# A change to a kernel

A Trainium2 kernel in raw Bass. Each change is traced through the code before it is run; then its result is given, and at the end why.

## The inputs

From the reference program:

~~~python
D_MODEL = 1024
BATCH = 1
SEQ = 128
DEPTH = 2
DEC_BATCH = 1
DEC_SEQ = 256
PAST_LEN = 128
GRID_W = 64
N_EVEN = (DEPTH + 1) // 2
N_ODD = DEPTH // 2
H_A = 4
DK_A = D_MODEL // 16
DV_A = D_MODEL // 8
GK_RANK = 16
GATE_TEMP = 16.0
H_B = 4
DK_B = D_MODEL // 16
DV_B = D_MODEL // 8
CHUNK = 64
REC_SIZES = (H_A * DK_A, H_A * DK_A, H_A * DV_A, H_A * DV_A, H_B * DK_B, H_B * DK_B, H_B * DV_B, H_B * DV_B, 2 * GK_RANK, 4 * H_B)
REC_IN = sum(REC_SIZES)
REC_OUT = H_A * DV_A + H_B * DV_B
HY_ORDER = 2
HY_EMB = 33
HY_BANDS = (HY_EMB - 1) // 2
HY_FFN = 64
HY_TARGET = 1e-2
HY_FAST_PCT = 0.3
HY_SLOW_PCT = 1.5
HY_MAX_DECAY = abs(math.log(HY_TARGET)) / HY_FAST_PCT
HY_MIN_DECAY = abs(math.log(HY_TARGET)) / HY_SLOW_PCT
N_GROUPS = 4
EXP_PER_GROUP = 4
N_EXPERTS = N_GROUPS * EXP_PER_GROUP
TOP_K = 2
D_EXPERT = D_MODEL // 2
N_MOD = 6
POS_THETA = 10000.0
EPS = 1e-6
kernel_name = 'hybrid_prefix_diffusion_gla_mlstm_hyena_hmoe'
~~~

The reference program's inputs, by name, type and shape:

~~~text
x_prompt: float32 [1, 128, 1024]
x_sample: float32 [1, 256, 1024]
state_gla: float32 [1, 1, 2, 4, 64, 128]
state_mlstm_c: float32 [1, 1, 2, 4, 64, 128]
state_mlstm_n: float32 [1, 1, 2, 4, 64]
state_mlstm_m: float32 [1, 1, 2, 4]
c: float32 [1, 1024]
c_ctx: float32 [1024]
norm1_w: float32 [2, 1024]
norm2_w: float32 [2, 1024]
norm_f_w: float32 [1024]
ada_w: float32 [2, 1024, 6144]
ada_b: float32 [2, 6144]
rec_w_in: float32 [1, 1024, 3120]
gla_gk_w: float32 [1, 2, 16, 256]
gla_gk_b: float32 [1, 2, 256]
mlstm_gate_b: float32 [1, 2, 2, 4]
gla_norm_w: float32 [1, 128]
mlstm_norm_w: float32 [1, 128]
rec_w_out: float32 [1, 1024, 1024]
hy_w_in: float32 [1, 1024, 3072]
hy_conv_w: float32 [1, 3, 3072]
hy_f_w1: float32 [1, 33, 64]
hy_f_b1: float32 [1, 64]
hy_f_freq1: float32 [1, 64]
hy_f_w2: float32 [1, 64, 64]
hy_f_b2: float32 [1, 64]
hy_f_freq2: float32 [1, 64]
hy_f_w3: float32 [1, 64, 4096]
hy_f_bias: float32 [1, 2, 1024]
hy_w_out: float32 [1, 1024, 1024]
moe_w_group: float32 [2, 1024, 4]
moe_b_group: float32 [2, 4]
moe_w_router: float32 [2, 1024, 16]
moe_b_router: float32 [2, 16]
moe_w_gate: float32 [2, 16, 1024, 512]
moe_w_up: float32 [2, 16, 1024, 512]
moe_w_down: float32 [2, 16, 512, 1024]
~~~

## The kernel

This version passes the check below. Parts that the changes do not touch are left out, as marked.

~~~python
import math
from contextlib import ExitStack
import numpy as np
import concourse.bass as bass
from concourse import mybir
F32 = mybir.dt.float32
U32 = mybir.dt.uint32
I32 = mybir.dt.int32
ALU = mybir.AluOpType
ACT = mybir.ActivationFunctionType
AX = mybir.AxisListType
P = 128
D = 1024
DC = D // P
LP, LS = 128, 256
T = LP + LS
NT = T // P
SEQS = [(0, LP), (LP, T)]
H = 4
DK, DV = 64, 128
# ... lines 21 to 23 left out
NE = NG * EPG
# ... lines 25 to 30 left out
CAPS = [CAP if r is None or r < HALF else CAP2 for r in RANK_AT]
BASES = [p * CAP if r is None else FIXED * CAP + r * CAP - max(r - HALF, 0) * (CAP - CAP2) for p, r in enumerate(RANK_AT)]
# ... lines 33 to 40 left out
RING = 6
SLOT = 4096
# ... lines 43 to 67 left out
        return np.linspace(np.float32(a), np.float32(b), n, dtype=np.float32)
# ... lines 69 to 86 left out
def build(nc, A, O):
    ctx = ExitStack()
    with ctx:
# ... lines 90 to 92 left out
        def S(name):
            if name not in semaphores:
                semaphores[name] = ctx.enter_context(nc.semaphore(name))
            return semaphores[name]
        ring = sb("ring", [P, RING, SLOT])
        xT = sb("xT", [P, DC, T])
        uT = sb("uT", [P, DC, T])
        tc_ = sb("tab_common", [P, 3 * P + NT + 4 + NE])
        ident, strict, iota = tc_[:, 0:P], tc_[:, P:2 * P], tc_[:, 2 * P:3 * P]
# ... lines 102 to 116 left out
        WORK = 19716
        work = sb("work", [P, WORK])
# ... lines 119 to 123 left out
        class Arena:
            def __init__(self):
                self.at, self.high = 0, 0
            def get(self, n, high=False, parts=P):
                if high:
                    a, self.high = self.high, self.high + n
                    assert self.high <= 2 * SLOT, self.high
                    return ring[0:parts, 4:6, :].rearrange("p a b -> p (a b)")[:, a:a + n]
                a, self.at = self.at, self.at + n
                assert self.at <= WORK, self.at
                return work[0:parts, a:a + n]
# ... lines 135 to 137 left out
        def claim(key, bank=None, keep=()):
            if bank is None:
# ... lines 140 to 290 left out
        slot_uses = [0] * RING
# ... lines 292 to 294 left out
        def add_load(key, slot, src, last, wait=None):
            slot_uses[slot] += 1
            loads[key] = (slot, slot_uses[slot], 0)
            order.append(("load", slot, src, last, wait))
        def ada_src(l, j):
            pair, two = j // 4, j % 4
            return A["ada_w"][l].rearrange("(k p) n -> p k n", p=P)[:, 2 * two:2 * two + 2, pair * 2048:(pair + 1) * 2048]
        def add_ada(l, j, slot):
            last = ("adam", l, j // 4) if j % 4 == 3 else ("ada_halves", 3 * ADA_PAIRS.index((l, j // 4)) + j % 4 + 1)
            add_load(("ada", l, j), slot, ada_src(l, j), last)
        def add_rec(n, slot):
            j, last = REC_ORDER[n]
            add_load(("rec", j), slot, cols(A["rec_w_in"][0], j), last)
        REC_ORDER = [(0, ("qka", 3)), (3, ("qkb", 3)), (1, ("va", 2)), (4, ("vb", 2)), (2, ("ra", 2)), (5, ("ob", 2))]
        for j in range(4):
            add_ada(0, j, j)
        for n, slot in enumerate((4, 5, 0, 1)):
            add_rec(n, slot)
        for j in range(4, 12):
            add_ada(0, j, 2 + j % 2)
        for j in range(4, 6):
            add_ada(1, j, 2 + j % 2)
        add_rec(4, 0)
        for j in range(6, 8):
            add_ada(1, j, 2 + j % 2)
        add_rec(5, 1)
        for j, slot in zip((0, 1, 2, 3, 8, 9, 10, 11), (2, 3, 0, 1) * 2):
            add_ada(1, j, slot)
        for j in range(2):
            add_load(("ro", j), 2 + j, cols(A["rec_w_out"][0], j), ("ro", 4 * j + 3))
# ... lines 325 to 331 stand in the diff
        HIN_SLOT = (3, 4, 1, 2, 3, 4)
        add_load("w3", 0, A["hy_f_w3"][0], ("filt", 3, NT - 1, 1))
        ahead = {0: order[-1:], 1: []}
        del order[-1:]
        for j in range(6):
            add_load(("hin", j), HIN_SLOT[j], cols(A["hy_w_in"][0], j), ("z", 4 * j + 3))
        for j in range(2):
            add_load(("ho", j), 2 - 2 * j, cols(A["hy_w_out"][0], j), ("ho", 4 * j + 3))
        moe_base[1] = list(slot_uses)
        add_moe(1)
        def loaded(eng, key):
            slot, use, _ = loads[key]
            eng.wait_ge(S(f"slot{slot}_loaded"), 16 * use)
            return ring[:, slot, :]
        def moe_src(l, kind, e):
            if kind < 2:
                w = (A["moe_w_gate"], A["moe_w_up"])[kind]
                return w[l, e].rearrange("(p k) n -> p k n", p=P)
            return A["moe_w_down"][l, e].rearrange("(k p) n -> p k n", p=P)
        adar = work[:, 18800:18800 + 512]
        a = Arena()
        x_in = a.get(NT * D).rearrange("p (j d) -> p j d", j=NT)
        pos_in = a.get(2 * D).rearrange("p (j d) -> p j d", j=2)
        vrows = a.get(3 * P).rearrange("p (a b) -> p a b", a=3)
        a = Arena()
        sq = a.get(DC * T).rearrange("p (k t) -> p k t", k=DC)
        a.at = 0
        B_ = a.get(4 * T).rearrange("p (m t) -> p m t", m=4)
# ... lines 360 to 396 left out
        kw = hm_.get(8 * DK, high=True).rearrange("p (c n) -> p c n", c=8)
        shw_in = hm_.get(DC * 4 * (NG + NE), high=True).rearrange("p (k a c) -> p k a c", k=DC, a=4)
        hs = gt.rearrange("p m t -> p (m t)").rearrange("p (j n) -> p j n", j=NT)
        osq = B_.rearrange("p m t -> p (m t)").rearrange("p (j n) -> p j n", j=NT)
        a = Arena()
        msq = a.get(DC * T).rearrange("p (k t) -> p k t", k=DC)
        a.at = 0
        stage = a.get(2 * NT * D)
        utok = a.get(NT * D).rearrange("p (j d) -> p j d", j=NT)
        ug = a.get(2 * D).rearrange("p (u d) -> p u d", u=2)
        a.at = 18436
        lg = a.get(NT * 20).rearrange("p (j c) -> p j c", j=NT)
        R4 = [a.get(NT * 4).rearrange("p (j c) -> p j c", j=NT) for _ in range(12)]
        R1 = [a.get(NT) for _ in range(10)]
        R5 = [a.get(NT * 5).rearrange("p (j c) -> p j c", j=NT) for _ in range(2)]
        R16 = [a.get(NT * 16).rearrange("p (j c) -> p j c", j=NT) for _ in range(4)]
        mask4, pos4 = (a.get(4 * NE).rearrange("p (j c) -> p j c", j=4) for _ in range(2))
        ridx = a.get(NT * 2).bitcast(U32).rearrange("p (j c) -> p j c", j=NT)
        cmax = a.get(2)
        rts = a.get(2 * P, parts=96)
        oh0 = a.get(NT * CAP).rearrange("p (j s) -> p j s", j=NT)
        a.at = 3840
        diag = a.get(2 * D).rearrange("p (v m n) -> p v m n", v=2, m=DC)
        a.at = 9216
        shift_bc = a.get(2 * D).rearrange("p (v d) -> p v d", v=2)
        a.at = 3072
        wrm = a.get(2 * DC * 32).rearrange("p (v k c) -> p v k c", v=2, k=DC)
        rkey, small, base, step_ = (a.get(NE) for _ in range(4))
# ... lines 425 to 432 stand in the diff
        sg = b.get(2 * P).rearrange("p (u n) -> p u n", u=2)
        hh = b.get(2 * P).rearrange("p (u n) -> p u n", u=2)
        hT = b.get(2 * P).rearrange("p (u n) -> p u n", u=2)
        ysb = b.get(2 * NTILE * 256).rearrange("p (u i n) -> p u i n", u=2, i=NTILE)
        assert b.at <= 2 * NT * D
        b = Arena()
        xov = b.get(D).rearrange("p (k s) -> p k s", k=DC)
        sov = b.get(DE)
        hov = b.get(DE)
        hovT = b.get(DE)
        yov = b.get(D)
        assert b.at <= 2 * NT * D
        x_out = utok
        x_tok = work[:, 12288:12288 + NT * D].rearrange("p (j d) -> p j d", j=NT)
        gate_bc = work[:, 15360:15360 + 2 * D].rearrange("p (v d) -> p v d", v=2)
        nf_bc = work[:, 17408:17408 + D]
        mix_w = uT[:, 0:2, :].rearrange("p k t -> p (k t)").rearrange("p (q n) -> p q n", q=2 * NT)
        spent = xT.rearrange("p k t -> p (k t)").rearrange("p (j d) -> p j d", j=NT)
        cmb = work[:, 0:2 * NT * D].rearrange("p (c j d) -> p c j d", c=2, j=NT)
        a = Arena()
        hsq = work[:, 2 * NT * D:3 * NT * D].rearrange("p (k t) -> p k t", k=DC)
        v_tok = a.get(NT * D).rearrange("p (j d) -> p j d", j=NT)
        x1_tok = a.get(NT * D).rearrange("p (j d) -> p j d", j=NT)
        x2T = a.get(DC * T).rearrange("p (k t) -> p k t", k=DC)
        hpm = a.get(6 * 512).rearrange("p (j s n) -> p j s n", j=NT, s=2)
        thy = a.get(14 * P)
        dcy = a.get(NT * D).rearrange("p (j n) -> p j n", j=NT)
        embT = a.get(T, parts=33)
        h1T = a.get(T, parts=64)
        h2T = a.get(T, parts=65)
        fprm = a.get(4, parts=64)
        hw1 = a.get(64, parts=33)
        hw2 = a.get(64, parts=64)
        assert a.at == 18436
        zall = a.get(2 * T)
        zc = zall.rearrange("p (u t) -> p u t", u=2)
        srt = zall[0:64, :].rearrange("p (u t) -> p u t", u=2)
        Kf = [ring[:, slot, 0:6 * 512].rearrange("p (q n) -> p q n", q=6) for slot in (5, 1)]
        Fo = ring[:, 1, 3072:4096].rearrange("p (r n) -> p r n", r=2)
        Fs = ring[:, 3, 0:2048].rearrange("p (g r n) -> p g r n", g=2, r=2)
        Pr = ring[:, 3, 2048:4096].rearrange("p (g r n) -> p g r n", g=2, r=2)
        Pi = ring[:, 4, 0:2048].rearrange("p (g r n) -> p g r n", g=2, r=2)
        Yp = ring[:, 4, 2048:3072].rearrange("p (r n) -> p r n", r=2)
        Yq = ring[:, 4, 3072:4096].rearrange("p (r n) -> p r n", r=2)
        def col(i):
            return vecT[:, i:i + 1]
        def mod(l, part, m, v):
            return ada[:, l, part * DC + m, v:v + 1]
# ... lines 481 to 491 left out
        def add_shift(eng, name, m):
            l, part = MODV[name]
            eng.wait_ge(S("xn"), UMODS.index(name) * DC + m + 1)
            for q, (a0, a1) in enumerate(SEQS):
                out, src, b_ = uT[:, m, a0:a1], squares[name][:, m, a0:a1], mod(l, part, m, q)
                ins = eng.activation(out, src, ACT.Identity, bias=b_)
# ... lines 498 to 508 left out
        def _(sp):
            slot_last = [None] * RING
            def load(item):
                _, slot, src, last, _ = item
                if isinstance(slot_last[slot], tuple) and slot_last[slot][0] == "ada_halves":
                    sp.wait_ge(S("ada_halves"), slot_last[slot][1])
                elif isinstance(slot_last[slot], int):
                    p = NE - 2 + slot // 3
                    full(sp, (slot_last[slot], p, "GU", TILES[p] - 1))
                elif slot_last[slot] is not None:
                    full(sp, slot_last[slot])
                if src.shape[0] == P:
                    dst = ring[:, slot, :].rearrange("p (k n) -> p k n", k=src.shape[1])
                else:
                    dst = ring[0:src.shape[0], slot, :]
                sp.dma_start(dst, src).then_inc(S(f"slot{slot}_loaded"), 16)
                slot_last[slot] = last
            def moe_loads(l):
                def load_part(kind, e, u):
                    k = 8 if kind < 2 else 4
                    sp.dma_start(ring[:, 3 * u + kind, :].rearrange("p (k n) -> p k n", k=k),
                                 moe_src(l, kind, e)).then_inc(S(f"slot{3 * u + kind}_loaded"), 16)
                def store(p):
                    u, n = p % 2, TILES[p]
                    for i in range(n):
                        evacuated(sp, (l, p, "Y", i))
                    dst = y_dram[BASES[p]:BASES[p] + CAPS[p], :].rearrange("(i t) (q n) -> q t i n", t=32, q=4)
                    for q in range(4):
                        sp.dma_start(dst[q], ysb[32 * q:32 * q + 32, u, 0:n, :]).then_inc(S(f"y{u}_stored"), 16)
                def expert_at(p):
                    if RANK_AT[p] is None:
                        return p
                    return sp.value_load(turns[0:1, RANK_AT[p]:RANK_AT[p] + 1], min_val=FIXED, max_val=NE - 1)
# ... lines 542 to 562 stand in the diff
                            full(sp, ("num", NT - 1, 1, 1))
                            full(sp, "shw")
                            sp.wait_ge(S("states_stored"), 16 * 14)
                        elif slot < 4 and slot_last[slot][0] == "ada_halves":
                            sp.wait_ge(S("ada_halves"), slot_last[slot][1])
                        elif slot < 4:
# ... lines 569 to 583 stand in the diff
                for slot in (0, 1, 3, 4):
                    slot_last[slot] = l
                for item in ahead[l]:
                    load(item)
                    for n in range(4):
                        sp.dma_start(ring[64:65, 0, n * D:(n + 1) * D], A["hy_f_bias"][0, n // 2:n // 2 + 1, :]).then_inc(S("w3_row_loaded"), 16)
                store(NE - 2)
                store(NE - 1)
                overflow_sp(l)
                for j in range(NT):
                    sp.wait_ge(S(f"token_rows_{j}"), 32 * (l + 1))
            def overflow_sp(l):
                sp.wait_ge(S("overflow_flag"), l + 1)
                over = sp.value_load(flag[0:1, 0:1], min_val=0, max_val=T + CAP - CAP2)
                with sp.If(over > CAP):
                    sp.nop().then_inc(S(f"over{l}_y_stored"), 16)
                    sp.wait_ge(S(f"over{l}_x_ready"), 1)
                    for c in range(OVF):
                        with sp.Fori(0, NE) as e:
                            n = e + NE * c
                            sp.wait_ge(S(f"over{l}_y_stored"), 16 * n + 16)
                            sp.dma_start(ug[:, 0, :], x_dram[ROWS:, :].rearrange("(e s) d -> e s d", s=P)[e + c * NE]).then_inc(S(f"over{l}_rows"), 16)
                            for kind in range(3):
                                k = 8 if kind < 2 else 4
                                sp.dma_start(ring[:, 1 + kind, :].rearrange("p (k n) -> p k n", k=k),
                                             moe_src(l, kind, e)).then_inc(S(f"over{l}_loaded"), 16)
                            sp.wait_ge(S(f"over{l}_y"), n + 1)
                            sp.dma_start(y_dram[ROWS:, :].rearrange("(e s) d -> e s d", s=P)[e + c * NE],
# ... lines 612 to 630 left out
        def _(pool):
# ... lines 632 to 642 left out
            base = w_in.shape[2] - 16
            pool.dma_start(wg[:, :, 0:32], w_in[:, :, base - 32:base]).then_inc(S("wg_loaded"), 16)
            for q in range(4):
                typ, d = q // 2, q % 2
                pool.dma_start(wg[:, :, 32 + 32 * q:36 + 32 * q],
                               w_in[:, :, base + 8 * d + 4 * typ:base + 8 * d + 4 * typ + 4]).then_inc(S("wg_loaded"), 16)
# ... lines 649 to 708 left out
            for dst, src in (
# ... lines 710 to 714 left out
            ):
                pool.dma_start(dst, src).then_inc(S("hy_small_loaded"), 16)
# ... lines 717 to 733 left out
            def moe(l):
# ... lines 735 to 743 left out
                for p in range(1, NE):
# ... lines 745 to 747 left out
                    pool.dma_start(ug[0:n, u, :], x_dram[BASES[p]:BASES[p] + n, :]).then_inc(S(f"rows{u}_loaded"), 16)
# ... lines 749 to 799 left out
        def _(act):
# ... lines 801 to 806 left out
            for dst, src in (
# ... lines 808 to 815 left out
            ):
                act.dma_start(dst, src).then_inc(S("vec_rows_loaded"), 16)
# ... lines 818 to 834 left out
            for j in range(NT):
                full(act, ("x", j, 0))
                free(act.copy(xT[:, 0:4, j * P:(j + 1) * P], bank(("x", j, 0))[:].rearrange("p (n t) -> p n t", n=4)), ("x", j, 0))
            def square_part(name, m):
                x_ready(act, name, m)
                act.activation(squares[name][:, m, :], xT[:, m, :], ACT.Square).then_inc(S("squares"), 1)
# ... lines 841 to 918 left out
            def mixed(j, hf):
                full(act, ("mixT", j, hf))
                free(act.copy(uT[:, 4 * hf:4 * hf + 4, j * P:(j + 1) * P], bank(("mixT", j, hf))[:].rearrange("p (n t) -> p n t", n=4)), ("mixT", j, hf))
# ... lines 922 to 949 left out
            def first_rows(j):
                act.wait_ge(S(f"token_rows_{j}"), 32)
                act.activation(cmb[:, 0, j, :], cmb[:, 0, j, :], ACT.Copy, scale=R1[4][:, j:j + 1]).then_inc(S("y_first"), 1)
            def moe(l):
# ... lines 954 to 962 left out
                act.activation(R1[8], bank(("rtt", l))[:, 96:192].rearrange("p (j c) -> p j c", j=NT)[:, :, 0], ACT.Sqrt,
# ... lines 964 to 966 left out
                for j in range(NT):
                    for hf in range(2):
# ... lines 969 to 971 left out
                        free(act.activation(dst, bank(key)[:].rearrange("p (m r k) -> p m r k", m=4, k=DC), ACT.Copy,
                                            scale=R1[6][:, j:j + 1]), key)
# ... lines 974 to 1036 left out
            for j in range(NT):
                for hf in range(2):
                    evacuated(act, ("yT", 0, j, hf))
                    c, t = slice(4 * hf, 4 * hf + 4), slice(j * P, (j + 1) * P)
                    act.activation(hsq[:, c, t], xT[:, c, t], ACT.Square).then_inc(S("squares"), 1)
# ... lines 1042 to 1044 left out
            for q, (a0, a1) in enumerate(SEQS):
                for m in range(DC):
                    act.wait_ge(S("xn"), (1 + q) * DC + m + 1)
                    ins = act.activation(uT[:, m, a0:a1], hsq[:, m, a0:a1], ACT.Identity, bias=mod(1, 0, m, q))
# ... lines 1049 to 1069 left out
            for j in range(NT):
                act.wait_ge(S("final_rows"), j + 2)
                chain(act.activation(spent[:, j, :], x_tok[:, j, :], ACT.Square, accum_out=R1[6][:, j:j + 1]))
                act.activation(R1[8][:, j:j + 1], R1[6][:, j:j + 1], ACT.Sqrt, bias=eps[:, 0:1],
                               scale=1.0 / D).then_inc(S("head_rms"), 1)
        @block.vector
        def _(v):
# ... lines 1077 to 1086 left out
            for j in range(NT):
                full(v, ("x", j, 1))
                free(v.tensor_copy(xT[:, 4:8, j * P:(j + 1) * P], bank(("x", j, 1))[:].rearrange("p (n t) -> p n t", n=4)), ("x", j, 1))
# ... lines 1090 to 1109 left out
            def modulate_hy():
                gains("hy")
                for j in range(NT):
                    evacuated(v, ("ss", "hy", j))
                    chain(v.reciprocal(rstd[:, j * P:(j + 1) * P], rstd[:, j * P:(j + 1) * P]))
                    if j != 1:
                        q = min(j, 1)
                        a0, a1 = SEQS[q]
                        for m in range(DC):
                            v.scalar_tensor_tensor(hsq[:, m, a0:a1], xT[:, m, a0:a1], mA[:, m, q:q + 1], rstd[:, a0:a1],
                                                   ALU.mult, ALU.mult).then_inc(S("xn"), 1)
            def residual(key, m, l, part):
                full(v, key)
                for q, (a0, a1) in enumerate(SEQS):
                    ins = v.scalar_tensor_tensor(xT[:, m, a0:a1], bank(key)[:, a0:a1], mod(l, part, m, q),
                                                 xT[:, m, a0:a1], ALU.mult, ALU.add)
# ... lines 1126 to 1128 left out
            for m in range(DC):
                v.tensor_tensor(sq[:, m, :], xT[:, m, :], rstd[:], ALU.mult).then_inc(S("xn"), 1)
# ... lines 1131 to 1133 left out
            for m in range(DC):
                for q, (a0, a1) in enumerate(SEQS):
                    ins = v.tensor_scalar(uT[:, m, a0:a1], sq[:, m, a0:a1], mA[:, m, q:q + 1], mod(0, 0, m, q), ALU.mult, ALU.add)
# ... lines 1137 to 1164 left out
            for m in range(4):
                for a0, a1 in SEQS:
                    src, dst = B_[:, m, a0:a1], gt[:, m, a0:a1]
                    if m >= 2:
                        src, dst = src[:, ::-1], dst[:, ::-1]
                    ins = v.tensor_tensor_scan(dst, bc(ones[:, 0:1], [P, a1 - a0]), src, 0.0, ALU.mult, ALU.add)
# ... lines 1171 to 1192 left out
            def scans(src, dst, op, init):
                for d in range(2):
                    for q, (a0, a1) in enumerate(SEQS):
                        r = slice(32 * d, 32 * d + 4)
                        s_, d_ = g36[r, src, a0:a1], g36[r, dst, a0:a1]
# ... lines 1198 to 1273 left out
            for j in range(NT):
                for d in range(2):
                    for hp in range(2):
# ... lines 1277 to 1282 left out
                        for hh_ in range(2):
                            dst = hs[:, j, (2 * hp + hh_) * DV:(2 * hp + hh_ + 1) * DV]
                            src = bank(key)[:, hh_ * 129:hh_ * 129 + DV]
                            if d == 0:
                                ins = v.tensor_scalar(dst, src, den[:, hh_:hh_ + 1], None, ALU.mult)
                            else:
                                ins = v.scalar_tensor_tensor(dst, src, den[:, hh_:hh_ + 1], dst, ALU.mult, ALU.add)
# ... lines 1290 to 1321 left out
            def route_weights(l):
# ... lines 1323 to 1331 left out
                for q in range(2):
                    ins = v.tensor_tensor(diag[:, q, :, :], bc(ident.unsqueeze(1), [P, DC, P]), bc(mA[:, :, q:q + 1], [P, DC, P]), ALU.mult)
# ... lines 1334 to 1336 left out
            free(v.tensor_copy(uT[:, 4:8, 2 * P:], bank(last)[:].rearrange("p (n t) -> p n t", n=4)), last)
# ... lines 1338 to 1352 left out
            def filter_weights(st):
# ... lines 1354 to 1357 left out
                row, mn, pl_ = ring[64:65, 0, plus:plus + 512], ring[0:64, 0, minus:minus + 512], ring[0:64, 0, plus:plus + 512]
                free(v.tensor_tensor(row, row, bank(("hb", st))[64:65, :], ALU.subtract), ("hb", st))
                chain(v.tensor_tensor(mn, mn, pl_, ALU.subtract))
                v.scalar_tensor_tensor(pl_, pl_, 2.0, mn, ALU.mult, ALU.add).then_inc(S("filter_weights"), 1)
            def filters(st):
                c = STAGES[st][0]
                v.wait_ge(S("decay_loaded"), 16)
                if st:
                    full(v, ("K", st - 1, K_ORDER[st - 1][5]))
                for j in range(NT):
                    for kind in range(2):
                        key = ("filt", st, j, kind)
                        full(v, key)
                        free(v.tensor_tensor(hpm[:, j, kind, :], bank(key)[:], dcy[:, j, c * 512:(c + 1) * 512], ALU.mult), key)
            def first_of(out, vals, tmp, top):
                chain(v.tensor_reduce(top, vals, AX.X, ALU.max))
                chain(v.tensor_tensor(tmp, vals, bc(top.unsqueeze(2), [P, NT, 4]), ALU.is_equal))
                chain(v.tensor_tensor(tmp, tmp, bc(w4.unsqueeze(1), [P, NT, 4]), ALU.mult))
                chain(v.tensor_reduce(R1[9], tmp, AX.X, ALU.max))
                chain(v.tensor_tensor(out, tmp, bc(R1[9].unsqueeze(2), [P, NT, 4]), ALU.is_equal))
            def final_rows():
                ms, rms_, r = R1[6], R1[8], R1[7]
                def scaled(j):
                    v.wait_ge(S("head_rms"), NT + j + 1)
                    chain(v.reciprocal(r[:, j:j + 1], rms_[:, j:j + 1]))
                    v.scalar_tensor_tensor(x_out[:, j, :], x_tok[:, j, :], r[:, j:j + 1], nf_bc, ALU.mult, ALU.mult).then_inc(S("out_rows"), 1)
                v.wait_ge(S("mod_rows_ready"), 6)
                v.wait_ge(S("mod_rows_loaded"), 112)
                for n in range(2 * NT):
                    evacuated(v, ("xk", n))
                for j in range(NT):
                    for hf in range(2):
                        key, half = ("cb", 1, j, hf), slice(hf * 512, (hf + 1) * 512)
                        full(v, key)
                        free(v.tensor_tensor(x_out[:, j, half], bank(key)[:], gate_bc[:, min(j, 1), half], ALU.mult), key)
                        evacuated(v, key)
                        ins = v.tensor_tensor(x_tok[:, j, half], x_tok[:, j, half], x_out[:, j, half], ALU.add)
                    ins.then_inc(S("final_rows"), 1)
                    if j:
                        scaled(j - 1)
                scaled(NT - 1)
            def moe(l):
                if l == 0:
                    v.wait_ge(S("mod_rows_stored"), 96)
                for n, key in enumerate((("rt", l), ("rs", l))):
                    full(v, key)
                    free(v.tensor_copy(rts[:, n * P:(n + 1) * P], bank(key)[0:96, 0:P]), key)
                v.wait_ge(S("token_rms"), l + 1)
                v.reciprocal(R1[6], R1[8]).then_inc(S("token_rstd"), 1)
                v.wait_ge(S("token_rstd"), l + 1)
                logits = bank(("rtt", l))[:, 0:96].rearrange("p (j c) -> p j c", j=NT)[:, :, 0:NG + NE]
                free(v.tensor_tensor(lg, logits, bc(R1[6].unsqueeze(2), [P, NT, NG + NE]), ALU.mult), ("rtt", l))
                evacuated(v, ("rtt", l))
                chain(v.tensor_tensor(lg, lg, route_c[:, l, :, :], ALU.add))
                goh, tmp, ein, oh1, oh2, e2, gin, gmsk, t4 = R4[:9]
                gmax, m1, m2, esum, w1, w2 = R1[:6]
                o1, o2, t16, rows = R16
                mask, pl = mask4[:, 0:NT, :], pos4[:, 0:NT, :]
                v.memset(mask4[:, NT, :], 0.0)
                v.memset(small, 0.0)
                v.memset(base[:, 0:1], 0.0)
                for p in range(1, FIXED):
                    v.memset(base[:, p:p + 1], float(BASES[p]))
# ... lines 1421 to 1458 left out
                v.tensor_scalar(base[:, FIXED:], rank, float(CAP), float(FIXED * CAP), ALU.mult, ALU.add)
                chain(v.tensor_scalar(late, rank, -float(HALF), 0.0, ALU.add, ALU.max))
                chain(v.scalar_tensor_tensor(base[:, FIXED:], late, -float(CAP - CAP2), base[:, FIXED:], ALU.mult, ALU.add))
                chain(v.tensor_tensor(step_, small, base, ALU.subtract))
                chain(v.tensor_tensor(step_, step_, obase, ALU.add))
                chain(v.tensor_tensor(rows, pl, bc(base.unsqueeze(1), [P, NT, NE]), ALU.add))
                chain(v.tensor_tensor(pl, pl, bc(small.unsqueeze(1), [P, NT, NE]), ALU.add))
                chain(v.scalar_tensor_tensor(t16, pl, float(CAP), bc(step_.unsqueeze(1), [P, NT, NE]), ALU.is_ge, ALU.mult))
                chain(v.tensor_tensor(rows, rows, t16, ALU.add))
                for c in range(1, OVF):
                    chain(v.tensor_scalar(t16, pl, float(CAP + c * P), float(NE * P - P), ALU.is_ge, ALU.mult))
                    chain(v.tensor_tensor(rows, rows, t16, ALU.add))
                for q, oh in ((0, o1), (1, o2)):
                    chain(v.tensor_tensor(t16, rows, oh, ALU.mult))
                    chain(v.tensor_reduce(R1[7 + q], t16, AX.X, ALU.add))
                    ins = v.tensor_copy(ridx[:, :, q:q + 1], R1[7 + q].unsqueeze(2))
                    if q == 0:
                        chain(ins)
                ins.then_inc(S("rows_known"), 1)
                v.wait_ge(S("exp_out"), l + 1)
                chain(v.tensor_reduce(esum, R5[1][:, :, 0:4], AX.X, ALU.add))
                e5 = R5[1][:, :, 4:5]
                chain(v.tensor_scalar(w1.unsqueeze(2), e5, 1.0, None, ALU.add))
                chain(v.tensor_tensor(w1, w1, esum, ALU.mult))
                chain(v.reciprocal(w1, w1))
                chain(v.tensor_tensor(w2.unsqueeze(2), w1.unsqueeze(2), e5, ALU.mult))
                rank0, expert = bc(rank[0:1].unsqueeze(1), [1, RANKS, RANKS]), bc(iota[0:1, FIXED:NE].unsqueeze(1), [1, RANKS, RANKS])
                chain(v.tensor_tensor(above[0:1], rank0, bc(iota[0:1, 0:RANKS].unsqueeze(2), [1, RANKS, RANKS]), ALU.is_equal))
                chain(v.tensor_tensor(above[0:1], above[0:1], expert, ALU.mult))
                chain(v.tensor_reduce(rank[0:1], above[0:1], AX.X, ALU.add))
                v.tensor_copy(turns[0:1], rank[0:1]).then_inc(S("turns_known"), 1)
                chain(v.tensor_tensor(cnt, cnt, small, ALU.add))
                chain(v.tensor_reduce(cmax[:, 0:1], cnt, AX.X, ALU.max))
                v.tensor_copy(flag, cmax[:, 0:1]).then_inc(S("overflow_flag"), 1)
                if l == 1:
                    for j in range(NT):
                        v.tensor_scalar(mix_w[:, 2 * j, :], ident, w1[:, j:j + 1], None, ALU.mult)
                        ins = v.tensor_scalar(mix_w[:, 2 * j + 1, :], ident, w2[:, j:j + 1], None, ALU.mult)
                    ins.then_inc(S("final_rows"), 1)
                def rows_in(p):
                    full(v, (l, p, "X", 1))
                    free(v.tensor_copy(xg[:, p % 2, 4:8, 0:CAPS[p]],
                                       bank((l, p, "X", 1))[:, 0:4 * CAP].rearrange("p (k s) -> p k s", k=4)[:, :, 0:CAPS[p]]), (l, p, "X", 1))
                def hidden(p, i):
                    par = (FIRST[p] + i) % 2
                    full(v, (l, p, "GU", i))
                    v.wait_ge(S("silu_out"), l * ALL_TILES + FIRST[p] + i + 1)
                    free(v.tensor_tensor(hh[:, par, :], bank((l, p, "GU", i))[:, P:2 * P], sg[:, par, :], ALU.mult), (l, p, "GU", i))
                def hidden_t(p, i):
                    full(v, (l, p, "HT", i))
                    free(v.tensor_copy(hT[:, (FIRST[p] + i) % 2, :], bank((l, p, "HT", i))[:, 0:P]), (l, p, "HT", i))
                hidden(0, 0)
                hidden(0, 1)
                hidden_t(0, 0)
                hidden(0, 2)
                hidden_t(0, 1)
                rows_in(1)
                for p in range(1, NE):
                    for i in range(TILES[p]):
                        if i:
                            hidden_t(p, i - 1)
                        else:
                            hidden_t(p - 1, TILES[p - 1] - 1)
                        hidden(p, i)
                        if i == 1 and p < NE - 1:
                            rows_in(p + 1)
                hidden_t(NE - 1, TILES[NE - 1] - 1)
                if l == 0:
                    filter_weights(0)
                v.wait_ge(S("overflow_flag"), l + 1)
# ... lines 1529 to 1547 left out
                else:
                    final_rows()
                    return
                def combined(j):
                    v.wait_ge(S(f"token_rows_{j}"), 32)
                    v.wait_ge(S("y_first"), j + 1)
                    v.scalar_tensor_tensor(cmb[:, 0, j, :], cmb[:, 1, j, :], w2[:, j:j + 1], cmb[:, 0, j, :],
                                           ALU.mult, ALU.add).then_inc(S("y_sum"), 1)
                def add_rows(j):
                    for hf in range(2):
                        key = ("yT", l, j, hf)
                        full(v, key)
                        for n in range(4):
                            m = 4 * hf + n
                            x = xT[:, m, j * P:(j + 1) * P]
# ... lines 1563 to 1574 left out
            for m in range(3 * DC):
                dst = zc[:, m % 2, :] if m < 2 * DC else x2T[:, m - 2 * DC, :]
                src = bank(("z", m))
                full(v, ("z", m))
                v.wait_ge(S("conv_mid"), m + 1)
                for tap, so, do in ((0, 0, 1), (2, 1, 0)):
                    w = col(V_CONV + tap * 3 * DC + m)
                    for a0, a1 in SEQS:
                        n = a1 - a0 - 1
                        ins = v.scalar_tensor_tensor(dst[:, a0 + do:a0 + do + n], src[:, a0 + so:a0 + so + n], w,
# ... lines 1585 to 1596 left out
            for st, (c, od) in enumerate(STAGES):
# ... lines 1598 to 1618 left out
                for q in ((1, 2, 0) if od == 0 else range(4)):
# ... lines 1620 to 1624 left out
                    else:
                        m = 4 * c + q
                        v.tensor_tensor(uT[:, m, 0:P], x2T[:, m, 0:P], bank(key)[:, 0:P], ALU.mult)
                        free(v.tensor_tensor(uT[:, m, P:T].rearrange("p (t h) -> p h t", h=2), x2T[:, m, P:T].rearrange("p (t h) -> p h t", h=2),
# ... lines 1629 to 1634 left out
        def _(pe):
            def transposes(key, blocks):
                opened(pe, key)
                for at, src in blocks:
                    p, n = src.shape
                    ins = pe.transpose(bank(key)[0:n, at:at + p], src, ident[0:p, 0:p])
# ... lines 1641 to 1680 left out
            def route_part(l, m):
# ... lines 1682 to 1688 left out
                for j in range(NT):
                    ins = pe.matmul(bank(key)[32 * j:32 * j + 32, 0:P], wrm[:, min(j, 1), m, :], xT[:, m, j * P:(j + 1) * P],
# ... lines 1691 to 1702 left out
            def wide(key, w, rows=P, fresh=None):
                opened(pe, key)
                for k in range(DC):
                    if fresh is not None:
                        u_ready(pe, fresh, k)
                    ins = pe.matmul(bank(key)[0:rows, 0:T], w(k), uT[:, k, :], start=(k == 0), stop=(k == DC - 1))
# ... lines 1709 to 1745 left out
            for name, jb in (("va", 1), ("vb", 4), ("ra", 2), ("ob", 5)):
                w = loaded(pe, ("rec", jb)).rearrange("p (k n) -> p k n", k=DC)
                for j in range(NT):
                    key = (name, j)
                    opened(pe, key)
                    done(accumulate(key, bank(key)[:], [(uT[:, k, j * P:(j + 1) * P], w[:, k, :]) for k in range(DC)]), key)
# ... lines 1752 to 1824 left out
            for h in range(H):
# ... lines 1826 to 1834 left out
                for d in range(2):
# ... lines 1836 to 1838 left out
                    done(pe.matmul(bank(key)[:, 0:T], bc(ident[0:36, r:r + 1], [36, P]), g36[:, 5, :], start=True, stop=True), key)
# ... lines 1840 to 1906 left out
            w3 = ring[:, 0, :]
# ... lines 1908 to 1934 left out
            def moe(l):
                key = ("rtt", l)
                opened(pe, key)
                for n in range(2):
                    evacuated(pe, (("rt", "rs")[n], l))
                    ins = pe.transpose(bank(key)[:, n * 96:(n + 1) * 96], rts[:, n * P:(n + 1) * P], ident[0:96, 0:96])
                done(ins, key)
                for j in range(NT):
                    for hf in range(2):
                        key = ("xt", l, j, hf)
                        opened(pe, key)
                        for n in range(4):
                            m = 4 * hf + n
                            ins = pe.matmul(bank(key)[:, n * P:(n + 1) * P], xT[:, m, j * P:(j + 1) * P], diag[:, min(j, 1), m, :],
# ... lines 1949 to 1958 left out
                base = moe_base[l]
                def rows_t(p, h):
                    u, n_ = p % 2, CAPS[p]
                    key = (l, p, "X", h)
                    if h == 0:
                        pe.wait_ge(S(f"rows{u}_loaded"), 16 * (l * (NE // 2 - 1 + u) + p // 2 + u))
                    opened(pe, key)
                    for n in range(4):
                        k = 4 * h + n
                        ins = pe.transpose(bank(key)[:, n * CAP:n * CAP + n_], ug[0:n_, u, k * P:(k + 1) * P], ident[0:n_, 0:n_])
                    done(ins, key)
                def gate_up(p, i, half):
                    u = p % 2
                    key = (l, p, "GU", i)
                    if half == 0:
                        if i == 0:
                            for h in range(2):
                                evacuated(pe, (l, p, "X", h))
                            for n in range(3 * u, 3 * u + 2):
                                pe.wait_ge(S(f"slot{n}_loaded"), 16 * (base[n] + 1 + p // 2))
                        opened(pe, key)
                    for k in range(4 * half, 4 * half + 4):
                        for q in range(4):
                            at = k * DE + q * P
                            ins = pe.matmul(bank(key)[32 * q:32 * q + 32, 0:2 * P].rearrange("p (a n) -> p a n", a=2),
                                            xg[:, u, k, 32 * i:32 * i + 32], ring[:, 3 * u:3 * u + 2, at:at + P],
                                            start=(k == 0), stop=(k == DC - 1))
                    if half == 1:
                        done(ins, key)
                def hidden_t(p, i):
                    key = (l, p, "HT", i)
                    opened(pe, key)
                    evacuated(pe, (l, p, "GU", i))
# ... lines 1992 to 2007 stand in the diff
                pe.wait_ge(S("first_slots"), l + 1)
                for h in range(2):
                    opened(pe, (l, 0, "X", h))
                for n, j in enumerate(BY_ROWS):
                    pe.wait_ge(S("u_rows"), NT * l + n + 1)
                    for h in range(2):
                        key = (l, 0, "X", h)
                        for q in range(4):
                            k = 4 * h + q
                            ins = pe.matmul(bank(key)[:, q * CAP:(q + 1) * CAP], utok[:, j, k * P:(k + 1) * P], oh0[:, j, :],
                                            start=(n == 0 and q == 0), stop=(n == NT - 1 and q == 3))
                        if n == NT - 1:
                            done(ins, key)
                def both_halves(p, i):
                    gate_up(p, i, 0)
                    gate_up(p, i, 1)
                both_halves(0, 0)
                both_halves(0, 1)
                hidden_t(0, 0)
                both_halves(0, 2)
                hidden_t(0, 1)
                down(0, 0)
                down(0, 1)
                rows_t(1, 0)
                rows_t(1, 1)
                for p in range(1, NE):
                    for i in range(TILES[p]):
                        late = (p, i - 1) if i else (p - 1, TILES[p - 1] - 1)
# ... lines 2036 to 2041 left out
                        if i == 1 and l == 1 and p in KEEP_AT:
                            n = KEEP_AT.index(p)
                            j = n // 2
                            transposes(("xk", n), [(m * P, xT[:, 4 * (n % 2) + m, j * P:(j + 1) * P]) for m in range(4)])
# ... lines 2046 to 2053 left out
                with pe.If(over > CAP):
                    for i in range(TILES[NE - 1]):
                        evacuated(pe, (l, NE - 1, "Y", i))
                    with pe.Fori(0, NE * OVF) as n:
                        pe.wait_ge(S(f"over{l}_rows"), 16 * n + 16)
                        for k in range(DC):
                            ins = pe.transpose(ps[k // 4][:, (k % 4) * P:(k % 4 + 1) * P], ug[:, 0, k * P:(k + 1) * P], ident)
                        ins.then_inc(S(f"over{l}_x"), 1)
                        pe.wait_ge(S(f"over{l}_xcopy"), 2 * n + 2)
                        for kind in range(2):
                            pe.wait_ge(S(f"over{l}_loaded"), 48 * n + 48)
                            w = ring[:, 1 + kind, :].rearrange("p (k n) -> p k n", k=DC)
# ... lines 2066 to 2068 left out
                        for k in range(4):
                            ins = pe.transpose(ps[4][:, k * P:(k + 1) * P], hov[:, k * P:(k + 1) * P], ident)
                        ins.then_inc(S(f"over{l}_ht"), 1)
                        pe.wait_ge(S(f"over{l}_hT"), n + 1)
                        w = ring[:, 3, :].rearrange("p (k n) -> p k n", k=4)
# ... lines 2074 to 2108 left out
                if l == 1:
                    pe.wait_ge(S("final_rows"), 1)
                    for j in range(NT):
                        pe.wait_ge(S(f"token_rows_{j}"), 32 * (l + 1))
                        for hf in range(2):
                            key = ("cb", l, j, hf)
                            opened(pe, key)
                            done(accumulate(key, bank(key)[:], [(mix_w[:, 2 * j + c, :], cmb[:, c, j, hf * 512:(hf + 1) * 512]) for c in range(2)]), key)
# ... lines 2117 to 2162 left out
            def project_out(m, ks):
                w = ring[:, loads[("ho", m // 4)][0], :].rearrange("p (k n) -> p k n", k=DC)
                for k in ks:
                    ins = pe.matmul(bank(("ho", m))[:, 0:T], w[:, k, (m % 4) * P:(m % 4 + 1) * P], uT[:, k, :],
# ... lines 2167 to 2210 left out
~~~

## The check

Each version is built for the chip and then run in the instruction-level simulator with its race detector on. The run must end, and the outputs must be finite and agree with the reference within bounds. A version can fail by a data race, a semaphore race, a deadlock, NaN or inf, wrong values, a read of memory that it has not written, or a refusal by the build. The simulator fills memory that was never written with NaN and refuses most reads of bytes that still belong to an earlier tile. The race detector takes semaphore waits and drains, with what follows from them, as order. Queue order serves between TensorE's matmuls and transposes, except in the row-tile case below; on another engine it does not order a compute instruction's write after an earlier compute instruction's read, whatever the distance. It also counts as data races, when nothing orders them, two engines on one PSUM bank and 32-partition quadrant, reads included; two matmuls from different row tiles of one tiling mode into one bank and quadrant; and two Pool instructions in which different Q7 cores both read or both write the same 16 partitions, the cores being counted from each operand's start partition. A wait on an engine's compute instruction covers its earlier compute instructions. Most reads of SBUF or PSUM bytes last written under another tensor's name are refused, padding included.

## Change 1, to the kernel above

~~~diff
--- before.py
+++ after.py
@@ -325,7 +325,7 @@
         def add_moe(l):
             order.append(("moe", l, [slot_uses[s] for s in range(RING)]))
             for s in range(RING):
-                slot_uses[s] += NE // 2 - (s == 5)
+                slot_uses[s] += {2: 6, 5: 5}.get(s, NE // 2)
         moe_base = {}
         moe_base[0] = list(slot_uses)
         add_moe(0)
@@ -425,8 +425,7 @@
         rank = a.get(RANKS)
         above = a.get(RANKS * RANKS).rearrange("p (e f) -> p e f", e=RANKS)
         assert a.at <= 3840
-        extra = [[uT.rearrange("p k t -> p (k t)")[:, k * D:(k + 1) * D] for k in range(3)] + [work[:, 11264:11264 + D]],
-                 [work[:, 11264 + k * D:11264 + (k + 1) * D] for k in range(4)]]
+        extra = [uT.rearrange("p k t -> p (k t)")[:, k * D:(k + 1) * D] for k in range(3)] + [work[:, 11264:11264 + D]]
         shift_in = work[:, 2 * NT * D:3 * NT * D].rearrange("p (v d) -> p v d", v=3)
         b = Arena()
         xg = b.get(2 * DC * CAP).rearrange("p (u k s) -> p u k s", u=2, k=DC)
@@ -542,21 +541,21 @@
                 def step(p):
                     u = p % 2
                     e = expert_at(p + 2)
-                    after = expert_at(p + 3) if p < 2 else e
+                    after = expert_at(p + 3) if p + 3 < NE else None
                     full(sp, (l, p, "GU", TILES[p] - 1))
                     load_part(0, e, u)
                     load_part(1, e, u)
-                    if p != 2:
+                    if p + 3 < NE:
                         full(sp, (l, p, "Y", TILES[p] - 1))
-                        load_part(2, after, u if p < 2 else 1 - u)
+                        if p % 3 == 2:
+                            load_extra(after)
+                        else:
+                            load_part(2, after, p % 3)
                     store(p)
-                def load_extra():
-                    if l == 0:
-                        src = moe_src(0, 2, 2)
-                        sp.dma_start(uT.rearrange("p k t -> p (k t)").rearrange("p (k n) -> p k n", k=3), src[:, 0:3, :]).then_inc(S("extra_loaded"), 16)
-                        sp.dma_start(extra[0][3], src[:, 3, :]).then_inc(S("extra_loaded"), 16)
-                    else:
-                        sp.dma_start(work[:, 11264:11264 + 4 * D].rearrange("p (k n) -> p k n", k=4), moe_src(1, 2, 2)).then_inc(S("extra_loaded"), 16)
+                def load_extra(e):
+                    src = moe_src(l, 2, e)
+                    sp.dma_start(uT.rearrange("p k t -> p (k t)").rearrange("p (k n) -> p k n", k=3), src[:, 0:3, :]).then_inc(S("extra_loaded"), 16)
+                    sp.dma_start(extra[3], src[:, 3, :]).then_inc(S("extra_loaded"), 16)
                 if l == 0:
                     for slot in (0, 1, 4, 5, 2, 3):
                         if slot == 4:
@@ -569,15 +568,15 @@
                             full(sp, slot_last[slot])
                         slot_last[slot] = None
                         load_part(slot % 3, slot // 3, slot // 3)
-                    load_extra()
+                    load_extra(2)
                 else:
                     full(sp, ("inv", 3, 3))
                     for slot in (1, 3, 4, 5):
                         load_part(slot % 3, slot // 3, slot // 3)
-                    load_extra()
                     for slot, m in ((2, 3), (0, DC - 1)):
                         full(sp, ("ho", m))
                         load_part(slot % 3, 0, 0)
+                    load_extra(2)
                 sp.wait_ge(S("turns_known"), l + 1)
                 for p in range(NE - 2):
                     step(p)
@@ -1992,16 +1991,16 @@
                     done(pe.transpose(bank(key)[:, 0:P], hh[:, (FIRST[p] + i) % 2, :], ident), key)
                 def down(p, i):
                     key = (l, p, "Y", i)
-                    n = 3 * (p % 2) + 2 if p < 2 else 5 - 3 * (p % 2)
-                    if i == 0 and p == 2:
-                        pe.wait_ge(S("extra_loaded"), (32, 48)[l])
+                    n = (2, 5, None)[p % 3]
+                    if i == 0 and n is None:
+                        pe.wait_ge(S("extra_loaded"), 32 * (5 * l + p // 3 + 1))
                     elif i == 0:
-                        pe.wait_ge(S(f"slot{n}_loaded"), 16 * (base[n] + max(1, (p + 1) // 2)))
+                        pe.wait_ge(S(f"slot{n}_loaded"), 16 * (base[n] + 1 + p // 3))
                     evacuated(pe, (l, p, "HT", i))
                     opened(pe, key)
                     for k in range(4):
                         for q in range(4):
-                            w = extra[l][k] if p == 2 else ring[:, n, k * D:(k + 1) * D]
+                            w = extra[k] if n is None else ring[:, n, k * D:(k + 1) * D]
                             ins = pe.matmul(bank(key)[32 * q:32 * q + 32, 0:256], hT[:, (FIRST[p] + i) % 2, 32 * k:32 * k + 32],
                                             w[:, q * 256:(q + 1) * 256], start=(k == 0), stop=(k == 3))
                     done(ins, key)
~~~

### Trace

1. The diff, in order.
- `add_moe`: per-layer use counts become 6 for slot 2, 5 for slot 5 and 8 for the rest.
- `extra`: one list for both layers, namely `uT` columns 0:3072 plus `work[11264:12288]`. Layer 1 formerly used `work[11264:15360]`.
- `step`: the down weights for p+3 are loaded after Y of p, into slot 2, slot 5 or `extra` by `p % 3`.
- `load_extra(e)`: two DMAs, 32 on `extra_loaded`, repeated within a layer.
- The first layer-0 call passes 2; the layer-1 call moves after the `ho` waits.
- `down`: buffer by `(2, 5, None)[p % 3]`, with new wait values.

2. Slot counts. With NE = 16, slot 2 serves p = 0, 3, 6, 9, 12, 15 (six), slot 5 serves 1, 4, 7, 10, 13 (five), and `extra` serves 2, 5, 8, 11, 14 (five). `{2: 6, 5: 5}` agrees. The gate and up slots 0, 1, 3, 4 serve eight each. The wait `16 * (base[n] + 1 + p // 3)` gives +1 at p = 0 and 1, +3 at p = 6, and +6 at p = 15, which is slot 2's last load. Nothing is off by one.

3. The `extra_loaded` values: `32 * (5 * l + p // 3 + 1)`. At l = 0, p = 2 this is 32, at p = 5 it is 64 and at p = 14 it is 160. At l = 1, p = 2 it is 192. Each call adds 16 + 16, and there are five calls per layer: the initial one and those of steps 2, 5, 8 and 11. Could two loads in flight mix their counts? The load for p = 5 is issued after `full(sp, (l, 2, "Y", ...))`, and Y of p = 2 stands behind PE's wait for 32. The earlier load has therefore landed in full, which is what the Trainium skill's DMA page asks of a shared completion count.

4. Can the sequence deadlock? Step p issues gate and up for p+2 after GU of p, and down for p+3 after Y of p. Down of p+2 was issued by step p-1, or initially for the downs of positions 0, 1, 2. Step 12 loads p = 15 into slot 2 (12 % 3 = 0); step 13 has p+3 = 16, loads no down and does not wait on Y itself, but `store(13)` waits through `evacuated`. PE needs no load whose issue depends on a later PE result, so no cycle appears.

5. Overwrites inside the rotation. Step p reloads the buffer that p itself read, after Y of p is complete, so the PE reads precede the DMA write. The `turns` table is behind `turns_known`. The number of `value_load` calls grows; whether registers are recycled is not printed, so nothing is concluded from it.

6. Layer 0 and `uT`. Is `uT` free until p = 14? The next printed writer is `act.activation(uT[:, m, a0:a1], hsq[:, m, a0:a1], ...)`, behind `xn`, which `modulate_hy` raises after `ss` and so after the combine. The combine waits for `token_rows_j`, fetched from the stored y rows, and `store(14)` waits for the evacuation of Y of p = 14. On the printed path the last `extra` read comes earlier.

7. Layer 0 and `work[11264:12288]`. `utok` takes 6144 to 9216 and `ug` takes 9216 to 11264, since `stage` ends at 2 * 3 * 1024 = 6144. The columns 11264 to 12288 lie between `ug` and `x_tok` (12288). These columns stay clear of both neighbours.

8. Layer 1 before the MoE. The earlier layer-1 load went to `work`; now three quarters go to `uT`, which `project_out` reads as `uT[:, k, :]`. The call stands after `full(sp, ("ho", m))` for m = 3 and DC - 1 = 7, so the last projection has completed. The move of the call covers that reader.

9. Layer 1 during the MoE. Which other names lie on `uT`? The printed line is `mix_w = uT[:, 0:2, :].rearrange(...)`: two blocks of T = 384, hence columns 0:768, as 2 * NT = 6 matrices of 128. `extra[0]` is `uT` columns 0:1024. They share all 768 columns. The diff does not alter `mix_w`.

10. Who writes `mix_w`? VectorE, in `moe(1)`: `if l == 1: ... v.tensor_scalar(mix_w[:, 2 * j, :], ident, w1[:, j:j + 1], ...)`, right after `overflow_flag` is raised and before `hidden(0, 0)`. Its reader is the final PE combine, `(mix_w[:, 2 * j + c, :], cmb[:, c, j, ...])`.

11. Does anything order the first layer-1 load of `uT` against that write? SP issues `load_extra(2)` before `sp.wait_ge(S("turns_known"), l + 1)`. Issue before that wait does not mean landing: completion is shown by `extra_loaded`, and the one printed waiter is PE at `down(2, 0)`. VectorE's printed waits before the `mix_w` write are on `rt`, `rs`, `token_rms`, `token_rstd`, `rtt` and `exp_out`, none raised after PE's wait for 192, since `down(2, 0)` itself needs VectorE's later `hidden(2, 0)`. PE's other slot waits also come in the expert loop, after VectorE has passed this point. So a DMA write and VectorE writes to `uT` columns 0:768 are unordered. This is a write-write race, and no timing choice closes it in the detector.

12. Consequences whatever the timing. If the DMA lands first, expert 2's down weights are overwritten by the diagonals. Either way the loads of steps 2, 5, 8 and 11 rewrite columns 0:1024 after the diagonals exist, as Y of p = 2 follows VectorE's `hidden(2, ...)`. The final combine then multiplies by expert weights in place of `mix_w`. Wrong values are certain too.

13. Other layer-1 places. `x_tok` starts at 12288, so the `xk` copies do not touch `extra[3]`. `gate_bc` and `nf_bc` start at 15360 and 17408, clear of it. The bytes belong to the tensor `uT` in each case, so a name change does not arise.

14. Weighing: counts, waits and the rotation hold. The fault is `extra[0]` over `mix_w` in layer 1. The unordered DMA and VectorE writes come at the start of that layer's MoE, ahead of the combine that would give wrong numbers. The forecast is a data race on `uT`, with wrong values behind it.

Verdict before the run: it fails with a data race (chance of passing: 3 in 100).

### Result

The version failed with a data race.

~~~text
RaceCondition: Single-core race (core 0)
WRITE(uT) without proper synchronization with prior op WRITE(uT) that updates extra_loaded to 176, but this WRITE only waited on extra_loaded >= 160. The prior op is SDMA packets on HWDGE queue of SP (qSPDynamicHW) engines 0,1,2,3,4,5,6,7,8,9,10,11,12,13,14,15 (#171 on engine 0).
Prior Instruction I-806 :  SP DMACopy out=[dt.float32@uT_set:[[3072, 128], [1024, 3], [1, 1024]]] in=[dt.float32@in_moe_w_down_set+9437184:[[1024, 128], [131072, 3], [1, 1024]]] queue=qSPDynamicHW mode=Copy oob_is_err=True cce_op=AluOpType.bypass single_packet=False ant_dge_precooked=True  update:S[extra_loaded]+=16
Current Instruction I-4800 : DVE TensorScalarPtr out=[dt.float32@uT_set:[[3072, 128], [1, 128]]] in=[dt.float32@tab_common_set:[[407, 128], [1, 128]], dt.float32@work_set+18652:[[19716, 128], [1, 1]]] op0=AluOpType.mult reverse0=False op1=AluOpType.bypass reverse1=False apply_transpose=False is_tensor_scalar_addr=False is_scalar_tensor_tensor=False is_tensor_tensor_scan=False negate_second_output=False 
~~~

## Trying a fix

Step 11 found it: I-4800 writes the first `mix_w` matrix on `uT` having waited only for `extra_loaded` 160, while I-806's layer-1 load raises it to 176. Later reloads destroy it too (step 12), so `mix_w` must be written after the last `extra` read.

~~~diff
--- before.py
+++ after.py
@@ -1490,9 +1490,4 @@
                 chain(v.tensor_reduce(cmax[:, 0:1], cnt, AX.X, ALU.max))
                 v.tensor_copy(flag, cmax[:, 0:1]).then_inc(S("overflow_flag"), 1)
-                if l == 1:
-                    for j in range(NT):
-                        v.tensor_scalar(mix_w[:, 2 * j, :], ident, w1[:, j:j + 1], None, ALU.mult)
-                        ins = v.tensor_scalar(mix_w[:, 2 * j + 1, :], ident, w2[:, j:j + 1], None, ALU.mult)
-                    ins.then_inc(S("final_rows"), 1)
                 def rows_in(p):
                     full(v, (l, p, "X", 1))
@@ -1525,4 +1520,10 @@
                 if l == 0:
                     filter_weights(0)
+                else:
+                    full(v, (l, NE - 2, "Y", TILES[NE - 2] - 1))
+                    for j in range(NT):
+                        v.tensor_scalar(mix_w[:, 2 * j, :], ident, w1[:, j:j + 1], None, ALU.mult)
+                        ins = v.tensor_scalar(mix_w[:, 2 * j + 1, :], ident, w2[:, j:j + 1], None, ALU.mult)
+                    ins.then_inc(S("final_rows"), 1)
                 v.wait_ge(S("overflow_flag"), l + 1)
                 over = v.value_load(flag[0:1, 0:1], min_val=0, max_val=T + CAP - CAP2)
~~~

Y of p = 14 follows PE's wait for `extra_loaded` 320, so VectorE's new wait covers all five layer-1 loads and every read of `extra`. `final_rows` keeps its count and order, and PE's combine still waits for it. The wait needs no later VectorE work. Remaining risks are a left-out reader of `final_rows` that runs early, a left-out reuse of `w1` or `w2`, and a later fault in the layer-1 rotation that the first race hid. Chance of passing: 85 in 100.

The patched version passed the check.

The passing run shows that the race is gone and that the added wait causes no deadlock. The patched version was not run on a chip. The patch cures the fault: `full(v, (l, NE - 2, "Y", ...))` puts the diagonals behind every load and read of `extra`. It gives up building them before the experts. "must be written after the last `extra` read" is too strong: columns outside `extra` would also serve.

## Why change 1 failed

Bytes under a rotating load buffer may carry another view only while no load writes them: each write and read of that view must be ordered against every load of those bytes, and no load may come between a write and the read that needs it. The first part comes from the race check, which takes semaphore waits and drains, with what follows from them, as order; the second keeps the values right.

The earlier kernel kept layer 1's `extra` in `work[11264:15360]`, away from `mix_w`. Its layer 0 used `uT` but wrote no `mix_w`.

A chip would be harmed: the ordering a kernel author has for a DMA is its completion semaphore, as the Trainium skill's DMA page states, and by the code the loads of steps 2, 5, 8 and 11 overwrite the diagonals before the combine (not run).

The trace in hindsight. Steps 9 to 11 decided it: the overlap on columns 0:768 and VectorE's missing wait. The message confirms the pair of writers.

Step 11, "PE's other slot waits also come in the expert loop": false. `both_halves(0, 0)` and `down(0, 0)` wait on slots before `for p in range(1, NE)`. None of these slot waits covers layer 1's first `extra` load, so the finding stands.

Step 13, "The bytes belong to the tensor `uT` in each case": false. `extra[3]`, `x_tok`, `gate_bc` and `nf_bc` are views of `work`.

Step 12's second fault, later loads over the diagonals, is also removed in the patched version; no run shows its wrong values. Step 5 left register recycling open; the patched version settles that for the simulator. Steps 6 and 11 rest on printed lines only, with some lines left out.

To carry over. When a buffer loaded once becomes a rotating one, or moves to a region formerly used in one layer only, list every other view of those columns in each layer. For each one, find what orders its writers and readers against every load, and check that no load falls between a write and its last read.
